# A change to a kernel

A Trainium2 kernel in Tile. Each change is traced through the code before it is run; then its result is given, and at the end why.

## The inputs

From the reference program:

~~~python
D_MODEL = 1024
BATCH = 1
SEQ = 1024
DEPTH = 2
CTX_LEN = 256
GRID_W = 64
CHUNK = 64
EPS = 1e-6
MLSTM_HEAD_DIM = 128
MLSTM_WIDTH = D_MODEL // 2
MLSTM_HEADS = MLSTM_WIDTH // MLSTM_HEAD_DIM
S5_WIDTH = D_MODEL - MLSTM_WIDTH
S5_GROUP = 16
S5_GROUPS = S5_WIDTH // S5_GROUP
S5_STATE = 64
GDN_HEAD_DIM = 128
GDN_WIDTH = D_MODEL
GDN_HEADS = GDN_WIDTH // GDN_HEAD_DIM
FFN_HIDDEN = ((8 * D_MODEL + 3 * 256 - 1) // (3 * 256)) * 256
EVEN_IN = 4 * MLSTM_WIDTH + 4 * MLSTM_HEADS + S5_WIDTH
ODD_IN = 4 * GDN_WIDTH + 4 * GDN_HEADS
kernel_name = "hybrid_mlstm_s5_gdn_prefix_dit"
~~~

The reference program's inputs, by name, type and shape:

~~~text
x: float32 [1, 1024, 1024]
c: float32 [1, 1024]
ctx: float32 [1, 256, 1024]
c_ctx: float32 [1024]
ada_w: float32 [2, 1024, 6144]
ada_b: float32 [2, 6144]
norm1_w: float32 [2, 1024]
norm2_w: float32 [2, 1024]
ffn_w1: float32 [2, 1024, 2816]
ffn_w3: float32 [2, 1024, 2816]
ffn_w2: float32 [2, 2816, 1024]
final_norm_w: float32 [1024]
ev_w_in: float32 [1, 1024, 2576]
ev_i_bias: float32 [1, 2, 4]
ev_f_bias: float32 [1, 2, 4]
ev_head_norm_w: float32 [1, 512]
ev_lam_re: float32 [1, 2, 32, 64]
ev_lam_im: float32 [1, 2, 32, 64]
ev_log_dt: float32 [1, 2, 32]
ev_b_re: float32 [1, 2, 32, 64, 16]
ev_b_im: float32 [1, 2, 32, 64, 16]
ev_c_re: float32 [1, 2, 32, 16, 64]
ev_c_im: float32 [1, 2, 32, 16, 64]
ev_d: float32 [1, 512]
ev_w_glu: float32 [1, 512, 1024]
ev_w_out: float32 [1, 1024, 1024]
od_w_in: float32 [1, 1024, 4128]
od_conv_w: float32 [1, 3, 3, 1, 3072]
od_a_log: float32 [1, 2, 8]
od_dt_bias: float32 [1, 2, 8]
od_head_norm_w: float32 [1, 1024]
od_w_out: float32 [1, 1024, 1024]
~~~

## The kernel

This version passes the check below. Parts that the changes do not touch are left out, as marked.

~~~python
from contextlib import ExitStack
import concourse.bass as bass
import concourse.tile as tile
from concourse import mybir
F32 = mybir.dt.float32
F32R = mybir.dt.float32r
BF16 = mybir.dt.bfloat16
I32 = mybir.dt.int32
AF = mybir.ActivationFunctionType
ALU = mybir.AluOpType
AX = mybir.AxisListType
PSUM = bass.MemoryType.PSUM
DRAM = bass.MemoryType.DRAM
P = 128
D = 1024
KB = D // P
NCTX = 256
NLAT = 1024
T = NCTX + NLAT
NCH = T // P
CHUNKS = [(0, 256), (256, 512), (768, 512)]
EPS = 1e-6
BIG = -1.0e30
FFN = 2816
HP = 400
Y1, Y2, Y3, Y4, Y5 = 3, 4, 3, 1, 2
N1, N2, N3, M2 = 40, 45, 68, 12
W1, W2, NI, NJ, NP, NK, NQ, NR = 1, 2, 2, 2, 4, 2, 10, 8
self_end = object()
class Kernel:
    def __init__(self, tc, ins, out, dumps=None, stop=None):
        self.tc = tc
        self.nc = tc.nc
        self.ins = ins
        self.out = out
        self.dumps = dumps or {}
        self.stop = stop
    def dump(self, name, ap):
        if name in self.dumps:
            self.nc.sync.dma_start(out=self.dumps[name], in_=ap)
    def pool(self, name, bufs=1, space=None, st=None, other=False):
        if other:
            self.tc.swap_default_side()
            try:
                return self.pool(name, bufs, space, st)
            finally:
                self.tc.swap_default_side()
        kw = {} if space is None else {"space": space}
        if space is not DRAM:
            kw["reuse_waits"] = "tile"
        return (st or self.ctx).enter_context(self.tc.tile_pool(name=name, bufs=bufs, **kw))
    def tri(self, out, fill_keep, fill_else, base, chan, step, op):
        nc = self.nc
        nc.gpsimd.memset(out, fill_keep)
        nc.gpsimd.affine_select(out=out, in_=out, pattern=[[step, out.shape[-1]]], compare_op=op,
                                fill=fill_else, base=base, channel_multiplier=chan)
    def constants(self):
        nc, c = self.nc, self.const
        self.ident = c.tile([P, P], F32, name="ident")
        self.tri(self.ident, 0.0, 1.0, 0, 1, -1, ALU.not_equal)
        self.ones = c.tile([P, P], F32, name="ones")
        nc.vector.memset(self.ones, 1.0)
    def rsqrt(self, out, v, pool, shape, iters=3):
        nc = self.nc
        t = pool.tile(shape, I32, name="rs_i")
        nc.vector.tensor_scalar(out=t, in0=v.bitcast(I32), scalar1=1, scalar2=None,
                                op0=ALU.logical_shift_right)
        nc.vector.tensor_scalar(out=out.bitcast(I32), in0=t, scalar1=-1.0, scalar2=float(0x5F3759DF),
                                op0=ALU.mult, op1=ALU.add)
        a = pool.tile(shape, F32, name="rs_a")
        for _ in range(iters):
# ... lines 72 to 78 stand in the diff
        raw = self.wraw.tile([P, KB * P], F32, name="w_raw")[:, :kb * m].rearrange("p (k n) -> p k n", n=m)
# ... lines 80 to 87 stand in the diff
    def mm3(self, ps, lhs, rhs, first, last):
        (lh, ll), (rh, rl) = lhs, rhs
        mm = self.nc.tensor.matmul
        mm(ps, lh, rh, start=first, stop=False)
        mm(ps, lh, rl, start=False, stop=False)
        mm(ps, ll, rh, start=False, stop=last)
    def dense(self, w, rhs, kb, n, c0=0, order=None, mid=0):
        ps = self.psd.tile([P, 512], F32, name="pd")
        for j, k in enumerate(order or range(kb)):
            if mid and j == kb // 2:
                self.pull(mid)
            self.mm3(ps[:, :n], (w[0][:, k, c0:c0 + P], w[1][:, k, c0:c0 + P]), rhs(k), j == 0, j == kb - 1)
        return ps[:, :n]
    def cond_vectors(self, cp):
        nc, ins = self.nc, self.ins
        rows = cp.tile([16, P], F32, name="c_rows")
        nc.sync.dma_start(out=rows[0:8], in_=ins["c"].rearrange("b (k p) -> (b k) p", p=P))
        nc.sync.dma_start(out=rows[8:16], in_=ins["c_ctx"].rearrange("(k p) -> k p", p=P))
        th = cp.tile([16, P], F32, name="c_th")
        nc.scalar.activation(out=th, in_=rows, func=AF.Tanh, scale=0.5)
        nc.vector.scalar_tensor_tensor(out=th, in0=th, scalar=1.0, in1=rows, op0=ALU.add, op1=ALU.mult)
        ps = self.psm.tile([P, 512], F32, name="c_ps", tag="pm")
        nc.tensor.transpose(ps[:, :16], th, self.ident[:16, :16])
        self.svec = self.const.tile([P, KB, 32], F32, name="svec")
        nc.vector.memset(self.svec, 0.0)
        nc.vector.tensor_scalar(out=self.svec[:, :, 0:2], in0=ps[:, :16].rearrange("p (v k) -> p k v", v=2),
                                scalar1=0.5, scalar2=None, op0=ALU.mult)
        self.mod = self.const.tile([P, 2, 48, 2], F32, name="mod")
        self.amod = self.const.tile([P, 2, 2, KB, 2], F32, name="amod")
    def cond_columns(self, cp):
        nc, ins = self.nc, self.ins
        self.adab = self.const.tile([P, 2, 48], F32, name="adab")
        for i in range(2):
            br = cp.tile([48, P], F32, name=f"b_rows{i}")
            nc.sync.dma_start(out=br, in_=ins["ada_b"][i].rearrange("(k p) -> k p", p=P))
            pb = self.psm.tile([P, 512], F32, name="b_ps", tag="pm")
            nc.tensor.transpose(pb[:, :48], br, self.ident[:48, :48])
            nc.vector.tensor_copy(self.adab[:, i], pb[:, :48])
        nr = cp.tile([64, P], F32, name="n_rows")
        nc.sync.dma_start(out=nr[0:16], in_=ins["norm1_w"].rearrange("i (k p) -> (i k) p", p=P))
        nc.sync.dma_start(out=nr[16:32], in_=ins["norm2_w"].rearrange("i (k p) -> (i k) p", p=P))
        nc.sync.dma_start(out=nr[32:36], in_=ins["ev_head_norm_w"].rearrange("i (k p) -> (i k) p", p=P))
        nc.sync.dma_start(out=nr[36:40], in_=ins["ev_d"].rearrange("i (k p) -> (i k) p", p=P))
        nc.sync.dma_start(out=nr[40:48], in_=ins["od_head_norm_w"].rearrange("i (k p) -> (i k) p", p=P))
        pn = self.psm.tile([P, 512], F32, name="n_ps", tag="pm")
        nc.tensor.transpose(pn[:, :48], nr[:48], self.ident[:48, :48])
        self.ncols = self.const.tile([P, 48], F32, name="ncols")
        nc.vector.tensor_copy(self.ncols, pn[:, :48])
        self.hnw = self.const.tile([P, 4], F32, name="hnw")
        nc.vector.tensor_scalar(out=self.hnw, in0=self.ncols[:, 32:36], scalar1=0.5, scalar2=None, op0=ALU.mult)
    def cond_steps(self, i, m):
        nc = self.nc
        w = self.ins["ada_w"][i]
        ps = self.psm.tile([P, 512], F32, name="a_ps", tag="pm")
        for k in range(KB):
            raw = self.araw.tile([P, D], F32, name="a_raw", tag="a_raw")
            self.last_load = nc.sync.dma_start(out=raw, in_=w[k * P:(k + 1) * P, m * D:(m + 1) * D]).ins
            for j in range(4):
                nc.tensor.matmul(ps[32 * j:32 * j + 32, :256], self.svec[:, k], raw[:, j * 256:(j + 1) * 256],
                                 start=(k == 0), stop=(k == KB - 1), tile_position=(0, 32 * j))
            if k < KB - 1:
                yield
        sb = self.small.tile([P, 256], F32, name="a_sb", bufs=1)
        nc.vector.tensor_copy(sb, ps[:, :256])
        pt = self.psm.tile([P, 512], F32, name="a_pt", tag="pm")
        for h in range(2):
            nc.tensor.transpose(pt[:, h * P:(h + 1) * P], sb[:, h * P:(h + 1) * P], self.ident)
        src = pt[:, :256].rearrange("p (h j r) -> p j h r", h=2, r=32)[:, :, :, 0:2]
        dst = self.mod[:, i, m * 8:(m + 1) * 8].rearrange("p (j h) v -> p j h v", h=2)
        bias = self.adab[:, i, m * 8:(m + 1) * 8].rearrange("p (j h) -> p j h", h=2).unsqueeze(3)
        nc.vector.tensor_tensor(out=dst, in0=src, in1=bias.to_broadcast([P, 4, 2, 2]), op=ALU.add)
        if m in (1, 4):
            s = m // 4
            nw = self.ncols[:, 16 * s + 8 * i:16 * s + 8 * i + 8].unsqueeze(2).to_broadcast([P, 8, 2])
            nc.vector.scalar_tensor_tensor(out=self.amod[:, i, s], in0=self.mod[:, i, m * 8:(m + 1) * 8], scalar=1.0,
                                           in1=nw, op0=ALU.add, op1=ALU.mult)
# ... lines 164 to 167 left out
    def norm_rstd(self, ssum_cols, n, scale=1.0 / D):
# ... lines 169 to 179 left out
    def norm_feed(self, key, b, x, first=0, last=KB - 1):
# ... lines 181 to 190 left out
        if b == last:
            self.sums[key].append(sq)
# ... lines 193 to 200 left out
    def acts(self, ci):
        n = CHUNKS[ci][1]
        return tuple(self.hy.tile([P, KB, n], F32R, name=f"h{p}{ci}") for p in "hl")
    def norm_part(self, i, s, ci, o, n, hs, rstd=None):
# ... lines 205 to 217 left out
        last = None
        for b in range(KB):
# ... lines 220 to 223 left out
            if last is not None:
                low(b - 1, last)
            last = tmp
            yield
        low(KB - 1, last)
    side = iter(())
    def pull(self, n=1):
        for _ in range(n):
            if next(self.side, self_end) is self_end:
                return
    def set_side(self, pieces):
        for _ in self.side:
# ... lines 236 to 253 left out
    def load_x(self, hs):
# ... lines 255 to 257 left out
        junk = hs[2][1].rearrange("p k t -> p (k t)")[:, :D]
        for ci, (t0, n) in enumerate(CHUNKS):
            xt = self.xp.tile([P, KB, n], F32, name=f"x{ci}")
            self.x.append(xt)
            src = self.ins["ctx"][0] if ci == 0 else self.ins["x"][0]
            r0 = 0 if ci == 0 else t0 - NCTX
            for j in range(n // P):
                raw = self.araw.tile([P, D], F32, name="x_raw", tag="a_raw")
                self.last_load = nc.sync.dma_start(out=raw, in_=src[r0 + j * P:r0 + (j + 1) * P, :]).ins
# ... lines 267 to 279 left out
    FWD = list(range(NCH))
    BWD = [1, 0] + list(range(NCH - 1, 1, -1))
    def even_consts(self):
        nc, c = self.nc, self.const
        self.cum = []
        for r in range(2):
# ... lines 286 to 289 left out
            self.cum.append(m)
# ... lines 291 to 293 left out
        for r in range(2):
# ... lines 295 to 300 left out
            self.maskb.append(mb)
# ... lines 302 to 327 left out
    def mlstm_gate_rows(self, hs, gp):
        nc, ins = self.nc, self.ins
# ... lines 330 to 332 left out
        hi, lo = (self.wsp.tile([P, KB * P], F32R, name=f"w_{x}").rearrange("p (k n) -> p k n", n=P) for x in ("hi", "lo"))
        for w in (hi, lo):
            nc.vector.memset(w.bitcast(F32), 0.0)
        raw4 = raw.rearrange("p k (g h) -> p k g h", h=4)
        hi4 = hi.rearrange("p k (g x) -> p k g x", x=32)[:, :, :, 0:4]
        lo4 = lo.rearrange("p k (g x) -> p k g x", x=32)[:, :, :, 0:4]
# ... lines 339 to 346 left out
        for ci, (t0, n) in enumerate(CHUNKS):
            ps = self.dense((hi, lo), lambda k: (hs[ci][0][:, k], hs[ci][1][:, k]), KB, n)
            nc.scalar.activation(out=grow[:, t0:t0 + n], in_=ps, func=AF.Identity, bias=bias)
            yield
    def mlstm_gates(self, gk):
# ... lines 352 to 405 left out
        d0 = gp.tile([64, NCH, P], F32, name="g_d0", tag="g_d0")
        nc.gpsimd.memset(d0, 0.0)
        nc.vector.tensor_copy(d0[0:32, 1:10, 0], ftr[0:32, 0:9])
        nc.vector.tensor_copy(d0[32:64, 0:1, P - 1], ftr[32:64, 1:2])
        nc.vector.tensor_copy(d0[32:64, 9:10, P - 1], ftr[32:64, 0:1])
        nc.vector.tensor_copy(d0[32:64, 2:9, P - 1], ftr[32:64, 3:10])
        d0f = d0.rearrange("p c t -> p (c t)")
# ... lines 413 to 465 left out
    def mlstm_load(self, h, t, dp, wp):
        nc = self.nc
        def load(nm, i, p):
            t[nm] = p.tile([P, T], F32, name=nm)
            return nc.sync.dma_start(out=t[nm], in_=self.p_dr[4 * h + i]).ins
        self.last_load = load("vT", 2, wp)
        with self.tc.issue_after(self.last_load):
            load("kT", 1, dp)
            load("qT", 0, dp)
            load("so", 3, dp)
    def mlstm_states(self, h, t, dp, wp):
# ... lines 477 to 480 left out
        kd = [wp.tile([P, NCH, P], F32, name=f"kd{r}") for r in range(2)]
# ... lines 482 to 506 left out
    def mlstm_weights(self, g, t, u, sp):
# ... lines 508 to 518 left out
        for r in range(2):
# ... lines 520 to 529 left out
            u["e"].append(e)
# ... lines 531 to 580 left out
    def mlstm_outputs(self, dp, wp, sp):
        ts = [{} for _ in range(4)]
        us = [{} for _ in self.GROUPS]
        states = iter(())
        self.mlstm_load(0, ts[0], dp, wp)
        yield from self.mlstm_states(0, ts[0], dp, wp)
        n = len(self.GROUPS)
        for i in range(n + 3):
            parts = []
            if 0 < i <= n:
                g = self.GROUPS[i - 1]
                parts.append((self.mlstm_heads(g, ts[g[0]], us[i - 1], sp), g[2] + 1))
            if i < n:
                g = self.GROUPS[i]
                parts.append((self.mlstm_weights(g, ts[g[0]], us[i], sp), 3))
                if i % 3 and g[0] < 3:
                    parts.append((self.take(states, 6), 6))
# ... lines 598 to 601 left out
            if i < n and i % 3 == 0 and g[0] < 4:
                h = self.GROUPS[i][0] + 1
                if h < 4:
                    self.mlstm_load(h, ts[h], dp, wp)
                    states = self.mlstm_states(h, ts[h], dp, wp)
# ... lines 607 to 611 left out
    def take(gen, n):
        for _ in range(n):
# ... lines 614 to 616 left out
    def emit(self, *streams):
        for _ in self.merge(streams):
# ... lines 619 to 626 left out
    def take(gen, n):
        for _ in range(n):
# ... lines 629 to 631 left out
    def run_pieces(self, *streams):
        with self.tc.manual_schedule(engines={mybir.EngineType.PE}):
            for _ in self.merge(streams):
                pass
    @staticmethod
    def merge(streams):
        turns = sorted(((j + 0.5) / n, i) for i, (_, n) in enumerate(streams) for j in range(n))
        for _, i in turns:
            if next(streams[i][0], self_end) is not self_end:
                yield
        for g, _ in streams:
# ... lines 643 to 646 left out
        nc, ins = self.nc, self.ins
# ... lines 648 to 762 left out
        nc, ins, k = self.nc, self.ins, self.s5k
# ... lines 764 to 874 left out
    def s5_inputs(self, hs, mp, wu):
        nc = self.nc
        w_in = self.ins["ev_w_in"][0]
        load = lambda ub: self.load_w(w_in, 0, KB, 2064 + ub * P, pool=wu if ub == 2 else None)
        self.u_dr = self.dr.tile([512, 8, self.C5], F32, name="u_dr")
        ws = [load(ub) for ub in range(3)]
        yield
        for ub, ci in [(ub, ci) for ci in range(3) for ub in range(3)] + [(3, ci) for ci in range(3)]:
            if ub == 3 and ci == 0:
                ws.append(load(3))
            t0, n = CHUNKS[ci]
            ps = self.dense(ws[ub], lambda k: (hs[ci][0][:, k], hs[ci][1][:, k]), KB, n)
# ... lines 887 to 974 left out
    def entry(self, hs, mp, keep, st):
        nc = self.nc
        norms = []
        def norm(ci):
            t0, n = CHUNKS[ci]
            rstd = self.norm_rstd(self.ssq[:, t0 // P:(t0 + n) // P], n // P)
            norms.append(self.norm_part(0, 0, ci, 0, n, hs[ci], rstd))
            emit(norms[ci], 2)
        def emit(gen, n=1000):
            for _ in self.take(gen, n):
# ... lines 985 to 1012 left out
        with self.tc.issue_after(self.last_load):
            for ci, (t0, n) in enumerate(CHUNKS):
                nc.sync.dma_start(out=self.x_dr[:, :, t0:t0 + n].rearrange("k p t -> p k t"), in_=self.x[ci])
        return u_in
    def mlstm_project(self, hs, mp):
# ... lines 1018 to 1020 left out
        for h in range(4):
            for i, (f, sc) in ((1, (AF.Copy, 128.0 ** -0.5)), (2, (AF.Copy, 1.0)), (0, (AF.Copy, 1.0)), (3, (AF.Tanh, 0.5))):
                w = self.load_w(w_in, 0, KB, i * 512 + h * P)
                for ci, (t0, n) in enumerate(CHUNKS):
# ... lines 1025 to 1029 left out
    def s5_glu(self, st):
# ... lines 1031 to 1043 left out
        for m in range(4):
            w = self.load_w(wg, 0, 4, (m * P, 512 + m * P))
# ... lines 1046 to 1053 left out
                nc.vector.scalar_tensor_tensor(out=bo[:, :, s0:s0 + ns].rearrange("p c s -> p s c"), in0=th[:, :ns * C].rearrange("p (s c) -> p s c", c=C),
                                               scalar=1.0, in1=pa.rearrange("p (s c) -> p s c", c=C), op0=ALU.add, op1=ALU.mult)
                if s0 == 6:
                    nc.sync.dma_start(out=self.ydr[4 + m], in_=bo.rearrange("p c s -> p (c s)"))
                yield
    def open_y(self, chunks):
        self.hst, self.yst = ExitStack(), ExitStack()
        self.hy = self.pool("hy", 1, st=self.hst)
        self.oq = self.pool("oq", 4, st=self.yst)
        self.ys = {ci: self.acts(ci) for ci in chunks}
    def load_y(self, k, scale):
        nc = self.nc
        t1 = T - NLAT if 0 not in self.ys else 0
        raw = self.oq.tile([P, T], F32, name="y_raw")
        nc.sync.dma_start(out=raw[:, t1:], in_=self.ydr[k, :, t1:])
        for ci, (yh, yl) in self.ys.items():
            y = raw[:, CHUNKS[ci][0]:CHUNKS[ci][0] + CHUNKS[ci][1]]
            nc.scalar.activation(out=yh[:, k], in_=y, func=AF.Copy, scale=scale)
            nc.vector.scalar_tensor_tensor(out=yl[:, k], in0=y, scalar=scale, in1=yh[:, k].bitcast(F32), op0=ALU.mult, op1=ALU.subtract)
    def out_proj(self, i, w_out, chunks, st, first, after):
        nc = self.nc
        self.yst.close()
        wr = self.pool("wr", KB // 2, st=st)
        ys = self.ys
        for ci in chunks:
            self.x[ci] = self.xp.tile([P, KB, CHUNKS[ci][1]], F32, name=f"x{ci}")
        for d in range(0, KB, 2):
            for ci in chunks:
                t0, n = CHUNKS[ci]
                nc.sync.dma_start(out=self.x[ci][:, d:d + 2], in_=self.x_dr[d:d + 2, :, t0:t0 + n].rearrange("k p t -> p k t"))
        def update(d, ci, ps):
            g = self.mod[:, i, 16 + d, (1 if ci == 0 else 0):(2 if ci == 0 else 1)]
            xd = self.x[ci][:, d]
            nc.vector.scalar_tensor_tensor(out=xd, in0=ps, scalar=g, in1=xd, op0=ALU.mult, op1=ALU.add)
            self.norm_feed((ci, 0), d, xd)
        def block(d, w, ci, mid=0):
            update(d, ci, self.dense(w, lambda k: (ys[ci][0][:, k], ys[ci][1][:, k]), KB, CHUNKS[ci][1], mid=mid))
        half = KB // 2
        with self.tc.manual_schedule(engines={mybir.EngineType.PE}):
            ws = [self.load_w(w_out, 0, KB, d * P) for d in range(2)]
            ps = {}
            for ks in (range(KB - 1), (KB - 1,)):
                for d, w in enumerate(ws):
                    for ci in chunks:
                        n = CHUNKS[ci][1]
                        if (d, ci) not in ps:
                            pool, tag = (self.psd, "pd") if len(ps) < 4 else (self.psm, "pm")
                            ps[d, ci] = pool.tile([P, 512], F32, name="po", tag=tag)[:, :n]
                        for k in ks:
                            self.mm3(ps[d, ci], (w[0][:, k], w[1][:, k]), (ys[ci][0][:, k], ys[ci][1][:, k]), k == 0, k == KB - 1)
                        if k == KB - 1:
                            update(d, ci, ps[d, ci])
            for d in range(2, half):
                w = self.load_w(w_out, 0, KB, d * P)
                for ci in chunks:
                    block(d, w, ci)
        ws = [self.load_w(w_out, 0, KB, d * P, pool=wr) for d in range(half, KB)]
        first()
        self.order.enter_context(self.in_order())
        for ci in chunks:
            for d in range(half, KB):
                block(d, ws[d - half], ci, 1 if d == half else 2)
                self.pull(1 if d == half else 2)
            self.set_side(after(ci))
    def ffn_load(self, i, m):
        return [self.load_w(self.ins[w][i], 0, KB, m * P) for w in ("ffn_w1", "ffn_w3")]
    def ffn(self, i, chunks, hs, w0, st, cond, unit, after, ready):
        nc, ins = self.nc, self.ins
        w2 = ins["ffn_w2"][i]
        G = 2 if i == 0 else 3
# ... lines 1124 to 1131 stand in the diff
            gl = gp.tile([P, nt], F32R, name="g_lo")
            for ci in chunks:
                t0, n = CHUNKS[ci][0] - T + nt, CHUNKS[ci][1]
                rhs = lambda k: (hs[ci][0][:, k], hs[ci][1][:, k])
                p1 = self.dense(w[0], rhs, KB, n, mid=mid)
                self.pull(mid)
                p3 = self.dense(w[1], rhs, KB, n, mid=4 * mid)
                self.pull(5 * mid)
                th = self.ntmp.tile([P, 512], F32, name="ntmp")
                nc.scalar.activation(out=th[:, :n], in_=p1, func=AF.Tanh, scale=0.5)
                nc.vector.scalar_tensor_tensor(out=th[:, :n], in0=th[:, :n], scalar=1.0, in1=p1, op0=ALU.add, op1=ALU.mult)
                nc.vector.tensor_tensor(out=th[:, :n], in0=th[:, :n], in1=p3, op=ALU.mult)
                nc.scalar.activation(out=gh[:, t0:t0 + n], in_=th[:, :n], func=AF.Copy, scale=0.5)
                nc.vector.scalar_tensor_tensor(out=gl[:, t0:t0 + n], in0=th[:, :n], scalar=0.5, in1=gh[:, t0:t0 + n].bitcast(F32),
                                               op0=ALU.mult, op1=ALU.subtract)
            gates[m] = (gh, gl)
        def down_block(ms, w, d, c0, ci, o, n):
            t0 = CHUNKS[ci][0] - T + nt + o
            rhs = lambda k: (gates[ms[k]][0][:, t0:t0 + n], gates[ms[k]][1][:, t0:t0 + n])
            ps = self.dense(w, rhs, len(ms), n, c0)
            g = self.mod[:, i, 40 + d, (1 if ci == 0 else 0):(2 if ci == 0 else 1)]
# ... lines 1153 to 1159 stand in the diff
                    for d in range(nw):
# ... lines 1161 to 1186 stand in the diff
                more(m)
            if gi + 1 < len(groups):
                more(groups[gi + 1][0])
            down(ms, gi + 1 == len(groups))
    def layer0(self):
        self.x_dr = self.dr.tile([KB, P, T], F32, name="x_dr")
        self.ydr = self.dr.tile([KB, P, T], F32, name="ydr")
        so = ExitStack()
        self.even_consts()
        mg = self.pool("mg", 1, st=so)
        s5, sg = ExitStack(), ExitStack()
        with ExitStack() as s0:
            sk = ExitStack()
            self.hy = self.pool("hp", 1, st=s0)
            mp = self.pool("mp", 2, st=s0)
            gr = self.pool("mgr", 1, st=s0)
            self.s5k = self.pool("s5q", 1, st=sk)
            hs = [self.acts(ci) for ci in range(3)]
            with ExitStack() as s1:
                self.xp = self.pool("xp", 1, st=s1)
                self.araw = self.pool("araw", 3, st=s1)
                self.ntmp = self.pool("ntmp", 2, st=s1)
                order = ExitStack()
# ... lines 1210 to 1216 stand in the diff
            work = self.chain(u_in, rows, self.take(proj, NI))
            self.emit((self.take(work, W1), W1), (self.s5_inputs_outputs(), 5))
            self.emit((self.take(work, W2), W2))
            self.emit((work, 6 + NI - W1 - W2), (self.s5_in_matrices(), 16))
            self.emit((self.take(proj, NJ), NJ))
            self.emit((self.take(proj, NP), NP), (self.s5_states(*s5p), 16))
            self.emit((self.take(proj, NK), NK))
# ... lines 1224 to 1229 stand in the diff
            wp = self.pool("mh", 1, st=s0)
            dp = self.pool("mh2", 2, st=s0)
            sp = self.pool("mhs", 2, st=s0)
            heads = self.mlstm_outputs(dp, wp, sp)
            s5out = self.s5_outputs(s5)
            self.emit((self.take(heads, N1), N1))
            self.emit((self.take(heads, N2), N2), (s5out, 16))
            s5.close()
            glu = self.s5_glu(sg)
            self.emit((heads, N3), (self.take(glu, M2), M2))
        so.close()
        self.open_y((0, 1, 2))
        for h in range(4):
            self.load_y(h, self.hnw[:, h:h + 1])
        for m in range(4):
            if 3 * m + 11 > M2:
                self.emit((self.take(glu, 3), 3))
            self.load_y(4 + m, 0.5)
        sg.close()
# ... lines 1249 to 1255 stand in the diff
        self.nacc = self.pool("nacc", 3, st=xst, other=True)
        self.ntmp = self.pool("ntmp", 4, st=xst, other=True)
        self.sums = {}
        hs, hn = {}, {}
        def norm2(ci):
            hs[ci] = self.acts(ci)
            return self.norm_part(i, 1, ci, 0, CHUNKS[ci][1], hs[ci])
        w0 = []
        self.order = ExitStack()
        with ExitStack() as s0:
            self.out_proj(i, w_out, chunks, s0, lambda: w0.extend(self.ffn_load(i, 0)), norm2)
        with ExitStack() as s0:
            if cond:
                self.araw = self.pool("araw", 2, st=s0, other=True)
            self.ffn(i, chunks, hs, w0, s0, self.cond_many(cond), 512 if i == 0 else 256, lambda ci, o, n: after(ci, o, n, hn), ready)
        return hn
    def layer1_norm(self, ci, o, n, hs):
        if o == 0:
            hs[ci] = self.acts(ci)
        yield from self.norm_part(1, 0, ci, o, n, hs[ci])
        if ci > 0:
            t0 = CHUNKS[ci][0] + o
            self.nc.sync.dma_start(out=self.x_dr[:, :, t0:t0 + n].rearrange("k p t -> p k t"), in_=self.x[ci][:, :, o:o + n])
    LCH = 8
    def odd_consts(self, c):
        nc = self.nc
        self.zerob = c.tile([P, P], BF16, name="zerob")
        nc.vector.memset(self.zerob, 0.0)
        self.sel3 = c.tile([P, 20, P], BF16, name="sel3")
        with ExitStack() as s1:
            t = self.pool("oct", 1, st=s1, other=True)
            f = t.tile([P, 20, P], F32, name="sel3_f")
            nc.gpsimd.memset(f, 0.0)
            for b in range(3):
                nc.gpsimd.affine_select(out=f, in_=f, pattern=[[-1, 20], [0, P]], compare_op=ALU.not_equal,
                                        fill=1.0, base=-32 * b, channel_multiplier=1)
            nc.vector.tensor_copy(self.sel3, f)
        m = {}
        def tri(name, parts):
            f = c.tile([P, P], F32, name="m_f", bufs=2)
            nc.gpsimd.memset(f, 1.0)
            for p0, p1, up in parts:
                s = 1 if up else -1
                nc.gpsimd.affine_select(out=f[p0:p1], in_=f[p0:p1], pattern=[[s, P]], compare_op=ALU.is_ge,
                                        fill=0.0, base=-s * p0, channel_multiplier=-s)
            t = c.tile([P, P], BF16, name="m_" + name)
            nc.gpsimd.tensor_copy(t, f)
            m[name] = t
        tri("u", [(0, P, True)])
        tri("l", [(0, P, False)])
        parts = [(0, 64, True), (64, P, False)]
        tri("q64", parts)
        tri("r64", [(a, b, not u) for a, b, u in parts])
        self.om = m
    def ln32(self, out, x, pool, shape):
        nc, V = self.nc, self.nc.vector
        ei = pool.tile(shape, I32, name="ln_e")
        mi = pool.tile(shape, I32, name="ln_m")
        V.tensor_scalar(out=ei, in0=x.bitcast(I32), scalar1=23, scalar2=None, op0=ALU.logical_shift_right)
        V.tensor_scalar(out=mi, in0=x.bitcast(I32), scalar1=0x7FFFFF, scalar2=0x3F800000, op0=ALU.bitwise_and, op1=ALU.bitwise_or)
        m = mi.bitcast(F32)
        a = pool.tile(shape, F32, name="ln_a")
        s = pool.tile(shape, F32, name="ln_s")
        ef = pool.tile(shape, F32, name="ln_f")
        V.tensor_scalar(out=ef, in0=ei, scalar1=-126.5, scalar2=None, op0=ALU.add)
        r2 = 0.7071067811865476
        V.tensor_scalar(out=a, in0=m, scalar1=r2, scalar2=1.0, op0=ALU.mult, op1=ALU.add)
        V.reciprocal(out=a, in_=a)
        V.tensor_scalar(out=s, in0=m, scalar1=r2, scalar2=-1.0, op0=ALU.mult, op1=ALU.add)
# ... lines 1325 to 1333 left out
    def gdn_gates(self, hs, gk):
        nc, ins = self.nc, self.ins
        tmp = ExitStack()
        gp = self.pool("dgt", 1, st=tmp, other=True)
        w_in = ins["od_w_in"][0]
        raw = gp.tile([P, KB, 32], F32, name="dg_raw")
        nc.sync.dma_start(out=raw, in_=w_in[:, 4096:4128].rearrange("(k p) n -> p k n", p=P))
        hi = gp.tile([P, KB, P], F32R, name="dg_hi")
        lo = gp.tile([P, KB, P], F32R, name="dg_lo")
        for w in (hi, lo):
            nc.vector.memset(w.bitcast(F32), 0.0)
        raw4 = raw.rearrange("p k (g h) -> p k g h", h=8)
        hi4 = hi.rearrange("p k (g x) -> p k g x", x=32)[:, :, :, 0:8]
        lo4 = lo.rearrange("p k (g x) -> p k g x", x=32)[:, :, :, 0:8]
# ... lines 1348 to 1354 left out
        for ci, (t0, n) in enumerate(CHUNKS):
            ps = self.dense((hi, lo), lambda k: (hs[ci][0][:, k], hs[ci][1][:, k]), KB, n)
# ... lines 1357 to 1396 left out
    def conv_taps(self):
        nc = self.nc
        self.wcv = self.const.tile([P, 24, 9], F32, name="wcv")
        for q in range(3):
            rows = self.wraw.tile([P, KB * P], F32, name="w_raw")
            nc.sync.dma_start(out=rows[:9], in_=self.ins["od_conv_w"][0].rearrange("a b o n -> (a b o) n")[:, q * D:(q + 1) * D])
            pt = self.psm.tile([P, 512], F32, name="cv_pt", tag="pm")
            for b in range(KB):
                nc.tensor.transpose(pt[:, b * 9:b * 9 + 9], rows[:9, b * P:(b + 1) * P], self.ident[:9, :9])
            nc.vector.tensor_copy(self.wcv[:, q * KB:(q + 1) * KB].rearrange("p b t -> p (b t)"), pt[:, :72])
    def conv_images(self, st):
# ... lines 1408 to 1410 left out
        for i in range(2):
# ... lines 1412 to 1415 left out
            self.img.append((g, l))
        self.nimg = 0
    def conv_input(self, hs, w, img, chunks, mid=0):
        nc = self.nc
        g, l = img
        for ci in chunks:
            t0, n = CHUNKS[ci]
# ... lines 1423 to 1425 left out
            else:
                r0 = 1 + (t0 - NCTX) // 64
                nc.scalar.copy(out=g[:, r0:r0 + n // 64, 1:65], in_=ps.rearrange("p (r c) -> p r c", c=64))
            self.pull(mid)
    def conv_block(self, hs, w0, blk, out, with_ctx, pool):
# ... lines 1431 to 1433 left out
        if blk not in self.early:
            w = self.load_w(self.ins["od_w_in"][0], 0, KB, w0)
# ... lines 1436 to 1471 left out
    def gdn_gate(self, hs, h, qp):
        nc = self.nc
        w = self.load_w(self.ins["od_w_in"][0], 0, KB, 3 * D + h * P)
        for ci in (1, 2):
            t0, n = CHUNKS[ci]
# ... lines 1477 to 1482 left out
    def gdn_project(self, hs, h, tp, qp, kp):
        kT = tp.tile([P, T], F32, name="d_fT", bufs=3)
        self.conv_block(hs, D + h * P, 8 + h, kT, True, qp)
# ... lines 1486 to 1492 left out
        self.conv_block(hs, 2 * D + h * P, 16 + h, vT, True, qp)
    def gdn_keys(self, h, kqv, pool, qp):
# ... lines 1495 to 1500 left out
        for _ in range(Y1):
            yield
        with self.tc.high_priority(offset=HP):
# ... lines 1504 to 1512 left out
            G, Gt = self.gcum[:, :, :, h], self.gtot[:, :, :, h]
            ei = pool.tile([P, 2, NCH], F32, name="d_ei")
            ej = pool.tile([P, 2, NCH], F32, name="d_ej")
            nc.vector.tensor_tensor(out=ei, in0=G, in1=lkb, op=ALU.add)
            nc.vector.tensor_tensor(out=ej, in0=self.lnb[:, :, :, h], in1=G, op=ALU.subtract)
# ... lines 1518 to 1522 left out
        for _ in range(Y2):
# ... lines 1524 to 1536 left out
        for _ in range(Y3):
# ... lines 1538 to 1548 left out
        for _ in range(Y4):
            yield
        for c0, k in ((0, 2), (2, 4), (6, 4)):
            gm = []
            cs = slice(c0, c0 + k)
            for r in range(2):
# ... lines 1555 to 1561 left out
                gm.append(e)
# ... lines 1563 to 1582 left out
            for _ in range(Y5):
# ... lines 1584 to 1676 left out
    def gdn_recur(self, h, t, pool, dp, sp):
# ... lines 1678 to 1683 left out
        acc = [self.psd.tile([P, 512], F32, name="e_acc", tag="pd") for _ in range(2)]
# ... lines 1685 to 1725 left out
            if i < NCH - 1:
                yield
        o = t["o"] = pool.tile([P, self.LCH, P], F32, name="e_out")
        for a in (1, 0):
            nc.scalar.copy(out=o[:, 4 * a:4 * a + 4].rearrange("p c d -> p (c d)"), in_=acc[a])
        t["z"] = pool.tile([P, NLAT], F32, name="e_z")
        nc.sync.dma_start(out=t["z"], in_=self.z_dr[h])
        yield
    def gdn_finish(self, h, t, sp):
        nc = self.nc
        o, z = t["o"], t["z"]
        hw = self.ncols[:, 40 + h:41 + h]
        for c0 in (4, 0):
            cs = slice(c0, c0 + 4)
            sq = sp.tile([P, 4, P], F32, name="e_r1")
            nc.gpsimd.tensor_tensor(out=sq, in0=o[:, cs], in1=o[:, cs], op=ALU.mult)
            ms = sp.tile([P, 4], F32, name="e_ms")
            nc.vector.tensor_reduce(out=ms, in_=sq, axis=AX.X, op=ALU.add)
            nc.vector.scalar_tensor_tensor(out=ms, in0=ms, scalar=1.0 / P, in1=self.gF[:, h, cs], op0=ALU.mult, op1=ALU.add)
            rs = sp.tile([P, 4], F32, name="e_rs")
            self.rsqrt(rs, ms, sp, [P, 4])
            nc.gpsimd.tensor_tensor(out=o[:, cs], in0=o[:, cs], in1=rs.unsqueeze(2).to_broadcast([P, 4, P]), op=ALU.mult)
            yield
            pt = self.psd.tile([P, 512], F32, name="e_py", tag="pd")
            for c in range(4):
                nc.tensor.transpose(pt[:, c * P:(c + 1) * P], o[:, c0 + c], self.ident)
            zz = z[:, c0 * P:(c0 + 4) * P]
            nc.vector.scalar_tensor_tensor(out=zz, in0=pt, scalar=hw, in1=zz, op0=ALU.mult, op1=ALU.mult)
            yield
        nc.sync.dma_start(out=self.ydr[h, :, NCTX:], in_=z)
    def gdn_heads(self, pool, dp, sp):
        def drive(main, fill):
            while True:
                with self.tc.high_priority(offset=600):
                    if next(main, self_end) is self_end:
                        break
                for f in fill:
                    next(f, None)
            for f in fill:
                for _ in f:
                    pass
        cst = 0.25 * 128.0 ** -0.5
        self.nc.vector.tensor_scalar(out=self.gF, in0=self.gF, scalar1=EPS / cst ** 2, scalar2=None, op0=ALU.mult)
        t = self.gdn_load(0, pool, dp)
        for _ in self.gdn_inverse(0, t, dp, sp):
            pass
        last = []
        for h in range(8):
            fill = []
            if h < 7:
                tn = self.gdn_load(h + 1, pool, dp)
                fill.append(self.gdn_inverse(h + 1, tn, dp, sp))
            drive(self.gdn_recur(h, t, pool, dp, sp), last + fill)
            last = [self.gdn_finish(h, t, sp)]
            t = tn
        for _ in last[0]:
            pass
    def layer1(self):
        nc, dr = self.nc, self.dr
        self.k_dr = dr.tile([8, P, T], F32, name="k_dr")
        self.kt_dr = dr.tile([8, P, NCH, P], F32, name="kt_dr")
        self.q_dr = dr.tile([8, 2, P, NLAT], F32, name="q_dr")
        self.v_dr = dr.tile([8, P, NCH, P], F32, name="v_dr")
        self.z_dr = dr.tile([8, P, NLAT], F32, name="z_dr")
        self.ca_dr = dr.tile([8, P, NCH, P], F32, name="ca_dr")
        self.at_dr = dr.tile([8, 2, P, self.LCH, P], F32, name="at_dr")
        self.bl_dr = dr.tile([4, 8, NCH, 32, 32], F32, name="bl_dr")
        self.bo_dr = dr.tile([4, 8, NCH, 3, 32, 32], F32, name="bo_dr")
        hs = self.hs
        s1 = ExitStack()
# ... lines 1796 to 1802 stand in the diff
        self.conv_input(hs, w[0], self.img[0], (2,))
        self.conv_input(hs, w[1], self.img[1], (2,))
        self.order.close()
        self.xst.close()
        with ExitStack() as s0:
            oc = self.pool("oc", 1, st=s0, other=True)
            gk = self.pool("dg", 1, st=s0, other=True)
            with s1:
                kp = self.pool("dk", 1, st=s1)
                qp = self.pool("dq", 2, st=s1)
                tp = self.pool("dT", 1, st=s1)
                self.rows3 = []
                for i in range(2):
                    t = kp.tile([P, P], BF16, name=f"rows3_{i}")
                    nc.vector.memset(t, 0.0)
                    self.rows3.append(t)
                order = ExitStack()
                for h in range(8):
                    if h == 0:
                        self.gdn_gates(hs, gk)
                        self.odd_consts(oc)
                        bp = self.pool("db", 1, st=s0, other=True)
                        self.base_prepare(bp)
                        order.enter_context(self.tc.manual_schedule(engines={mybir.EngineType.PE}))
                    self.gdn_project(hs, h, tp, qp, kp)
                    if h in (3, 6):
                        self.gdn_base(h - 3, 3, bp)
                self.set_side(iter(()))
                self.gdn_base(6, 2, bp)
                order.close()
            self.hst.close()
            with ExitStack() as s1:
                pool = self.pool("e1", 1, st=s1)
                dp = self.pool("e2", 2, st=s1)
                sp = self.pool("e3", 2, st=s1)
                self.c0 = pool.tile([P, NCH, 3, P], F32, name="e_c0")
                self.oz = pool.tile([P, 2, NCH, P], F32, name="e_oz")
                nc.gpsimd.memset(self.c0, 0.0)
                nc.gpsimd.memset(self.oz, 0.0)
                self.gdn_heads(pool, dp, sp)
        fst = ExitStack()
        self.fin = self.pool("fin", 2, st=fst)
        self.finw = self.fin.tile([P, D], F32, name="fin_w", bufs=1)
        nc.sync.dma_start(out=self.finw, in_=self.ins["final_norm_w"].rearrange("(o n) -> o n", o=1).to_broadcast([P, D]))
        self.open_y((1, 2))
        for k in range(KB):
            self.load_y(k, 0.5)
        self.out_ffn(1, self.ins["od_w_out"][0], (1, 2), [], self.final)
        self.set_side(iter(()))
        self.order.close()
        self.xst.close()
        self.hst.close()
        fst.close()
    def final(self, ci, o, n, _):
        nc = self.nc
        xs = [self.x[ci][:, b, o:o + n] for b in range(KB)]
        rstd = self.norm_rstd(self.norm_sums((ci, o), n), n // P)
        for j in range(n // P):
            ot = self.fin.tile([P, D], F32, name="fin_o")
            for hf in range(2):
                pt = self.psm.tile([P, 512], F32, name="fin_ps", tag="pm")
                for b in range(4):
                    nc.tensor.transpose(pt[:, b * P:(b + 1) * P], xs[hf * 4 + b][:, j * P:(j + 1) * P], self.ident)
                nc.vector.scalar_tensor_tensor(out=ot[:, hf * 512:hf * 512 + 512], in0=pt, scalar=rstd[:, j:j + 1],
                                               in1=self.finw[:, hf * 512:hf * 512 + 512], op0=ALU.mult, op1=ALU.mult)
                yield
            r0 = CHUNKS[ci][0] + o - NCTX + j * P
            nc.sync.dma_start(out=self.out[0, r0:r0 + P, :], in_=ot)
    def body(self):
        self.layer0()
        self.layer1()
TC_OPTS = dict(schedule_with_timeline_sim=True)
_INS = ["x", "c", "ctx", "c_ctx", "ada_w", "ada_b", "norm1_w", "norm2_w", "ffn_w1", "ffn_w3", "ffn_w2", "final_norm_w",
        "ev_w_in", "ev_i_bias", "ev_f_bias", "ev_head_norm_w", "ev_lam_re", "ev_lam_im", "ev_log_dt", "ev_b_re", "ev_b_im",
        "ev_c_re", "ev_c_im", "ev_d", "ev_w_glu", "ev_w_out", "od_w_in", "od_conv_w", "od_a_log", "od_dt_bias",
        "od_head_norm_w", "od_w_out"]
def kernel(**inputs):
# ... lines 1880 to 1883 left out
    arrays, ins = {}, {}
    for name in _INS:
        a = np.ascontiguousarray(inputs[name])
        arrays[f"in_{name}_dram"] = a
        ins[name] = nc.dram_tensor(f"in_{name}_dram", a.shape, mybir.dt.from_np(a.dtype), kind="ExternalInput").ap()
    out = nc.dram_tensor("out_0_dram", (1, NLAT, D), F32, kind="ExternalOutput").ap()
# ... lines 1890 to 1893 left out
~~~

## The check

Each version is built for the chip and then run in the instruction-level simulator with its race detector on. The run must end, and the outputs must be finite and agree with the reference within bounds. A version can fail by a data race, a semaphore race, a deadlock, NaN or inf, wrong values, a read of memory that it has not written, or a refusal by the build. The simulator fills memory that was never written with NaN and refuses most reads of bytes that still belong to an earlier tile. Tile gives a tile its slot at its first write; tiles of one tag take their slots in the order in which the code first writes them, while other ready work may be reordered; a deadlock over slots is found when the kernel is built.

## Change 1, to the kernel above

~~~diff
--- before.py
+++ after.py
@@ -72,7 +72,7 @@
             nc.vector.tensor_tensor(out=a, in0=out, in1=out, op=ALU.mult)
             nc.vector.scalar_tensor_tensor(out=a, in0=a, scalar=-0.5, in1=v, op0=ALU.mult, op1=ALU.mult)
             nc.vector.scalar_tensor_tensor(out=out, in0=a, scalar=1.5, in1=out, op0=ALU.add, op1=ALU.mult)
-    def load_w(self, w, r0, kb, cols, n=P, pool=None):
+    def load_w(self, w, r0, kb, cols, n=P, pool=None, place=None):
         nc = self.nc
         cols = cols if isinstance(cols, tuple) else (cols,)
         m = n * len(cols)
@@ -80,8 +80,8 @@
         for j, c in enumerate(cols):
             nc.sync.dma_start(out=raw[:, :, j * n:(j + 1) * n], in_=w[r0:r0 + kb * P, c:c + n].rearrange("(k p) n -> p k n", p=P))
         pool = pool or self.wsp
-        hi = pool.tile([P, KB * P], F32R, name="w_hi")[:, :kb * m].rearrange("p (k n) -> p k n", n=m)
-        lo = pool.tile([P, KB * P], F32R, name="w_lo")[:, :kb * m].rearrange("p (k n) -> p k n", n=m)
+        place = place or [pool.tile([P, KB * P], F32R, name=f"w_{p}") for p in ("hi", "lo")]
+        hi, lo = (t[:, :kb * m].rearrange("p (k n) -> p k n", n=m) for t in place)
         nc.scalar.copy(out=hi, in_=raw)
         self.w_lo_engine.tensor_tensor(out=lo, in0=raw, in1=hi.bitcast(F32), op=ALU.subtract)
         return hi, lo
@@ -1124,8 +1124,6 @@
         nt = sum(CHUNKS[ci][1] for ci in chunks)
         gp = self.pool("fg", G + 1, st=st)
         nb = FFN // P
-        nw = 8 // G
-        wp = self.pool("fw", KB // nw - 2, st=st) if G > 2 else None
         gates = {}
         def up(m, w, mid=0):
             gh = gp.tile([P, nt], F32R, name="g_hi")
@@ -1153,7 +1151,8 @@
             xd = self.x[ci][:, d, o:o + n]
             nc.vector.scalar_tensor_tensor(out=xd, in0=ps, scalar=g, in1=xd, op0=ALU.mult, op1=ALU.add)
         def down(ms, last):
-            load = lambda d0: self.load_w(w2, ms[0] * P, len(ms), d0 * P, n=nw * P, pool=wp if last and d0 >= 2 * nw else None)
+            nw = 4 if len(ms) < 3 else 2
+            load = lambda d0, place=None: self.load_w(w2, ms[0] * P, len(ms), d0 * P, n=nw * P, place=place)
             if not last:
                 for d0 in range(0, KB, nw):
                     w = load(d0)
@@ -1161,26 +1160,28 @@
                         for ci in chunks:
                             down_block(ms, w, d0 + d, d * P, ci, 0, CHUNKS[ci][1])
                 return
-            ws = [load(d0) for d0 in range(0, KB, nw)]
+            ws = [load(d0) for d0 in range(0, KB // 2, nw)]
+            spare = [h.rearrange("p k t -> p (k t)") for h in self.acts(2)]
+            ws += [load(d0, [h[:, d0 * 512:(d0 + nw) * 512] for h in spare]) for d0 in range(KB // 2, KB, nw)]
             self.order.enter_context(self.in_order())
-            is_last = lambda ci, o, n: ci == chunks[-1] and o + n == CHUNKS[ci][1]
             for ci in chunks:
                 n = min(unit, CHUNKS[ci][1])
                 for o in range(0, CHUNKS[ci][1], n):
                     for d in range(KB):
-                        if d == nw and is_last(ci, o, n):
+                        if ci == chunks[-1] and o + n == CHUNKS[ci][1] and d in (nw, 2 * nw):
                             ready()
                         down_block(ms, ws[d // nw], d, d % nw * P, ci, o, n)
                         self.norm_feed((ci, o), d, self.x[ci][:, d, o:o + n])
                         self.pull((0, 1, 0, 1, 2, 2, 2, 2)[d])
                     self.set_side(after(ci, o, n))
-        groups = [list(range(max(m, 0), m + G)) for m in range(nb % G - G if nb % G else 0, nb, G)]
+        groups = [list(range(max(m, 0), m + G)) for m in range((nb - 3) % G - G, nb - 3, G)] + [list(range(nb - 3, nb))]
+        groups = [ms for ms in groups if ms]
         up(0, w0, 1)
         self.set_side(iter(()))
         self.order.close()
         def more(m):
             up(m, self.ffn_load(i, m))
-            for _ in range(4):
+            for _ in range(8 if m == 1 else 4):
                 next(cond, None)
         for gi, ms in enumerate(groups):
             for m in ms[1:]:
@@ -1210,7 +1211,6 @@
                 order.enter_context(self.in_pe_order())
                 u_in = self.entry(hs, mp, mg, s1)
             self.even_select(mg)
-            self.conv_taps()
             proj = self.mlstm_project(hs, mp)
             rows = self.mlstm_gate_rows(hs, gr)
             s5p = self.pool("s5s", 1, st=s5, other=True), self.pool("s5t", 2, st=s5, other=True)
@@ -1224,6 +1224,7 @@
             self.emit((self.take(proj, NQ), NQ), (self.s5_out_matrices(), 8))
             sk.close()
             self.emit((self.take(proj, NR), NR), (self.mlstm_gates(mg), 9))
+            self.conv_taps()
             self.araw = self.pool("araw", 4, st=s0)
             self.emit((proj, 48 - NI - NJ - NK - NP - NQ - NR), (self.cond_many([(0, m) for m in range(2, 5)]), 24))
         with ExitStack() as s0:
@@ -1249,7 +1250,7 @@
         order.close()
         self.early_w = []
         self.hs = self.out_ffn(0, self.ins["ev_w_out"][0], (0, 1, 2), [(0, 5)] + [(1, m) for m in range(6)], self.layer1_norm,
-                               lambda: self.early_w.append(self.load_w(self.ins["od_w_in"][0], 0, KB, D)))
+                               lambda: self.early_w.append(self.load_w(self.ins["od_w_in"][0], 0, KB, 0 if self.early_w else D)))
     def out_ffn(self, i, w_out, chunks, cond, after, ready=lambda: None):
         xst = self.xst = ExitStack()
         self.xp = self.pool("xp", 1, st=xst, other=True)
@@ -1796,7 +1797,6 @@
         self.conv_images(s1)
         self.early = (8, 0)
         w = self.early_w
-        w.append(self.load_w(self.ins["od_w_in"][0], 0, KB, 0))
         self.conv_input(hs, w[0], self.img[0], (0, 1), 1)
         self.conv_input(hs, w[1], self.img[1], (1,), 4)
         self.set_side(iter(()))
~~~

### Trace

1. The hunks in order.
 - `load_w` gains `place=None`. The w_hi/w_lo pair is either allocated as before or taken from two given APs.
 - `ffn` loses the pool "fw" and the fixed `nw`.
 - `down` takes `nw` from the group size. The last group puts two of its four weight pairs into a new `self.acts(2)` pair (pool "hy", tags hh2 and hl2).
 - `ready()` runs at two values of d.
 - The grouping of the 22 FFN blocks changes, and `more(1)` pulls 8 conditioning steps.
 - `conv_taps` moves later in layer 0 (w_raw, a "pm" PSUM bank, `wcv`).
 - The second early weight moves from `layer1` into `ready`.

2. `load_w` itself. `place or [pool.tile([P, KB * P], F32R, name=f"w_{p}") for p in ("hi", "lo")]` gives the names w_hi and w_lo, in that order, as before. Then `t[:, :kb * m]` and the rearrange apply the same shape. With `place` set, nothing is taken from wsp. No operand changes engine or dtype: `nc.scalar.copy` and `self.w_lo_engine.tensor_tensor` still have SBUF operands, now possibly inside an F32R hy tile, all on partitions 0 to 127. This closes.

3. The groups.
 - Layer 0, G=2: (22-3)%2-2 = -1, so m = -1, 1, 3, ..., 17. This gives [0], [1,2], ..., [17,18], then [19,20,21].
 - Layer 1, G=3: 19%3-3 = -2, so m = -2, 1, 4, ..., 16. This gives [0], [1,2,3], ..., [16,17,18], [19,20,21].
 - All 22 blocks appear once in each. The filter for empty groups removes nothing.

4. Do three gates fit in "fg" with G+1 = 3 slots in layer 0?
 - `up(0)` and `more(1)` write gates 0 and 1, then `down([0])` reads 0.
 - `more(2)` takes the third slot. `more(3)` takes slot 0, whose last reader was `down([0])`, already traced. Live: 1, 2, 3.
 - After `down([1,2])`, blocks 4 and 5 take the freed slots.
 - End: `more(18)` and `more(19)` leave 17, 18, 19 live. After `down([17,18])`, `more(20)` and `more(21)` leave 19, 20, 21, exactly three.
 - Each slot's last reader is traced before the next tile's first write, so no cycle arises. Layer 1 needs four at most (16, 17, 18, 19) and has G+1 = 4.

5. Weight shapes. For len 1, `nw` = 4, n = 512, and kb*m = 512. For len 2 it is 2*512 = 1024. For len 3, `nw` = 2 and 3*256 = 768. All fit the 1024 columns of w_raw. Every non-last group loops `range(0, KB, nw)` with `w[..][:, k, c0:c0+P]` and c0 = d*P up to (nw-1)*128, inside n. The last group has len 3 in both layers, so `ws[d // nw]` indexes 0 to 3 for d = 0 to 7.

6. The spare area. `ws` starts with d0 = 0 and 2 from wsp. Then d0 = 4 uses columns 2048:3072 and d0 = 6 uses 3072:4096 of the flattened [P, 8*512] tile, 1024 columns each, of which 768 are used. The two ranges are disjoint and inside 4096. Columns 0:2048 are never written. Are they ever read? `dense` reads only `w[..][:, k, c0:c0+P]` of the returned views, which `load_w` has written. Closed.

7. Does the spare pair overwrite activations still needed?
 - Its tags are those of `hs[2]`, made by `norm2` through `self.acts(ci)`. The last readers of `hs[2]` are the `dense` calls in `up(21)`, traced before `down(ms, True)`.
 - Tile delays the spare's first write until those PE reads are done.
 - Next holder in layer 0: `layer1_norm` runs `hs[ci] = self.acts(ci)` for ci=2. That generator is created by `self.set_side(after(ci, o, n))` after all eight `down_block` calls of chunk 2. Its first write waits only for instructions traced earlier.
 - While chunks 0 and 1 are normalised, `acts(0)` and `acts(1)` use other tags.
 - In layer 1, `final` takes no hy tile. No cycle.

8. wsp slots. The printed code does not show the count, so two is taken as the tight case.
 - `ws[0]` and `ws[1]` hold both.
 - In the last unit of chunk 2, d=0,1 use ws[0] and d=2,3 use ws[1].
 - `if ... d in (nw, 2 * nw): ready()` comes before `down_block` for d=2 and d=4. The first early weight waits for d=1 and the second for d=3; both are earlier in PE order.
 - Could ws[0] be read again afterwards? The condition needs `ci == chunks[-1] and o + n == CHUNKS[ci][1]`, so no unit follows.
 - After that no `load_w` appears in the printed lines before the four `conv_input` calls consume both weights. Closed.

9. Which columns? At the first call `self.early_w` is empty, so the argument is D; at the second it is 0. `w[0]` is then the block at D and `w[1]` the block at 0, matching `self.early = (8, 0)` and the removed append. In layer 1 `ready` is the default `lambda: None`, so two calls do nothing.

10. Conditioning. `down_block` reads `self.mod[:, i, 40 + d]`, written by step m=5, which is first in layer 0's list as `(0, 5)`. Before the change, the first `down` followed `more(1)` and `more(2)`, that is 4+4 advances. Now it follows `more(1)` alone, with 8. `cond_steps` yields 7 times (k<7), and the eighth advance runs k=7 and the write to `self.mod`. `cond_many` is left out, but the number of advances ahead of the first `down` is unchanged. Later totals are 8+20*4 = 88 against 84 before, so the remaining layer 1 vectors are not later.

11. `conv_taps` moved.
 - Its `w_raw` tile is written by DMA on rows[:9] and only `rows[:9, ...]` is transposed. Each transpose writes 9 PSUM columns; 72 are copied and all 72 were written. `wcv` is not read before layer 1.
 - It now follows `emit(... (self.mlstm_gates(mg), 9))`, and `cond_many` begins only afterwards, so the printed generators that use "pm" tiles are not suspended halfway there.
 - `proj` may be suspended, but each `load_w` consumes its raw tile before returning. PE order then waits only for a DMA and for evacuations already traced. Closed as far as the printed lines show.

12. Removed "fw": its only user was the old `load` lambda, now replaced. The outer `nw`, `wp` and `is_last` have no remaining use in the rewritten `down`. SBUF need falls, since hy gains no tag.

13. PSUM. Every `dense` group still opens with `start` at j=0 and closes at kb-1, now with kb = 1, 2 or 3. For kb=1, `first` is true on the first mm3 product and `last` on the third, so the three products accumulate. The Trainium skill says that the first matmul of a group must clear the bits, and here it does.

14. Weighing. No step leaves a fault. The riskiest new access is the write of weights into the slot of `hs[2]`, followed by layer 1's own `acts(2)`. It closes because `spare` is first written after `up(21)` and `set_side(after(ci, o, n))` follows the last `down_block`. The residual risk lies in unprinted parts such as `in_order`, `cond_many` and the wsp size. Forecast: the version passes.

Verdict before the run: it passes the check (chance of passing: 88 in 100).

### Result

The version passed the check.

## Why change 1 passed

A near version read memory that it had not written, or went out of bounds:

~~~text
RuntimeError: Attempt to read data for sbuf tensor mod_152 (id: 24) accessed memory that's uninitialized
~~~

From that version to this one:

~~~diff
--- before.py
+++ after.py
@@ -1182,5 +1182,5 @@
         def more(m):
             up(m, self.ffn_load(i, m))
-            for _ in range(4):
+            for _ in range(8 if m == 1 else 4):
                 next(cond, None)
         for gi, ms in enumerate(groups):
~~~

The easiest place to break was the new first group. `groups` now begins with `[0]` in layer 0, where it began with `[0, 1]`, so only `more(1)` runs before the first `down`; earlier both `more(1)` and `more(2)` did. `down_block` reads `self.mod[:, i, 40 + d]`, which conditioning step `(0, 5)` writes. `cond_steps` yields 7 times, while `k < KB - 1`, and writes `dst` only on its eighth advance.

`range(8 if m == 1 else 4)` gives those 8 advances before `down([0])` is traced. The near version's `range(4)` gives 4, so the `mod` columns had no writer ahead of the read. Its message, "sbuf tensor mod_152 ... uninitialized", names that tile. The message gives no instruction, so the read in `down_block` is the likely one.

The rule comes from the code's advance counts and the message: the write must be traced before the read. Three other risks close in the printed lines: three live gates against `G + 1` slots, disjoint `spare` columns, and `ready()` called after the last use of `ws[0]` and then of `ws[1]`.

On a chip. No chip run of this version is shown, and a pass in the simulator leaves that open.

The trace in hindsight. The forecast was right. Step 10 decided it: 4+4 advances before the change, 8 from `more(1)` now, the eighth writing `self.mod`. Its totals recount: 8+20*4 = 88 against 21*4 = 84.

Step 12 is too wide: "SBUF need falls" holds in layer 1 only, since "fw" was made only `if G > 2`; in layer 0 `wp` was None and the pools of `ffn` keep their size.

Step 14 ranked the `spare` write as riskiest, but the near run failed on the conditioning pace.

Step 8 rested on a guessed wsp count, steps 10 and 11 partly on the left-out `cond_many` and `mlstm_gates`. The pass settles these for the simulator.

To carry over. When a regrouping of work shortens what is traced before a first consumer, and a side generator is advanced in that work, recount the advances up to the generator's write and compare them with the consumer's first read.
